# A change to a kernel

A Trainium2 kernel in raw Bass for eight cores. Each change is traced through the code before it is run; then its result is given, and at the end why.

## The inputs

From the reference program:

~~~python
D_MODEL = 2048
BATCH = 2
SEQ = 4096
DEPTH = 1
N_HEADS_MOBA = 8
HEAD_DIM_MOBA = 128
MOBA_BLOCK = 256
MOBA_TOPK = 3
MOBA_Q_CHUNK = 32
N_HEADS_RET = 8
HEAD_DIM_RET_QK = 128
HEAD_DIM_RET_V = 256
RET_CHUNK = 128
ROPE_BASE = 10000.0
N_GROUPS = 4
EXPERTS_PER_GROUP = 8
N_EXPERTS = N_GROUPS * EXPERTS_PER_GROUP
EXPERT_TOPK = 2
D_EXPERT = 512
RMS_EPS = 1e-6
GN_EPS = 1e-6
NEG_BIG = -1e30
W_MOBA = N_HEADS_MOBA * HEAD_DIM_MOBA
W_RET_QK = N_HEADS_RET * HEAD_DIM_RET_QK
W_RET_V = N_HEADS_RET * HEAD_DIM_RET_V
IN_SIZES = (W_MOBA, W_MOBA, W_MOBA, W_RET_QK, W_RET_QK, W_RET_V, W_RET_V, D_MODEL, D_MODEL)
N_IN = sum(IN_SIZES)
kernel_name = "hybrid_moba_retention_hmoe_block"
def setup_inputs(seed: int = 0) -> dict:
    key = jax.random.key(seed)
    ks = jax.random.split(key, 16)
    f = jnp.float32
    n = jax.random.normal
    return {
        "x": n(ks[0], (BATCH, SEQ, D_MODEL), f),
        "norm_mix_w": 1.0 + 0.05 * n(ks[1], (DEPTH, D_MODEL), f),
        "w_in": n(ks[2], (DEPTH, D_MODEL, N_IN), f) * D_MODEL ** -0.5,
        "ret_gn_w": 1.0 + 0.05 * n(ks[3], (DEPTH, W_RET_V), f),
        "w_branch_moba": n(ks[4], (DEPTH, W_MOBA, D_MODEL), f) * W_MOBA ** -0.5,
        "w_branch_ret": n(ks[5], (DEPTH, W_RET_V, D_MODEL), f) * W_RET_V ** -0.5,
        "w_out": n(ks[6], (DEPTH, D_MODEL, D_MODEL), f) * D_MODEL ** -0.5,
        "norm_ffn_w": 1.0 + 0.05 * n(ks[7], (DEPTH, D_MODEL), f),
        "w_router_group": n(ks[8], (DEPTH, D_MODEL, N_GROUPS), f) * D_MODEL ** -0.5,
        "b_router_group": 0.01 * n(ks[9], (DEPTH, N_GROUPS), f),
        "w_router_expert": n(ks[10], (DEPTH, N_GROUPS, D_MODEL, EXPERTS_PER_GROUP), f) * D_MODEL ** -0.5,
        "b_router_expert": 0.01 * n(ks[11], (DEPTH, N_GROUPS, EXPERTS_PER_GROUP), f),
        "w_expert_gate": n(ks[12], (DEPTH, N_EXPERTS, D_MODEL, D_EXPERT), f) * D_MODEL ** -0.5,
        "w_expert_up": n(ks[13], (DEPTH, N_EXPERTS, D_MODEL, D_EXPERT), f) * D_MODEL ** -0.5,
        "w_expert_down": n(ks[14], (DEPTH, N_EXPERTS, D_EXPERT, D_MODEL), f) * D_EXPERT ** -0.5,
        "norm_final_w": 1.0 + 0.05 * n(ks[15], (D_MODEL,), f),
    }
~~~

## The kernel

This version passes the check below. Parts that the changes do not touch are left out, as marked.

~~~python
from contextlib import ExitStack
import numpy as np
import ml_dtypes
import concourse.bass as bass
import concourse.mybir as mybir
from concourse.bass_utils import run_bass_kernel_spmd
F32 = mybir.dt.float32
BF16 = mybir.dt.bfloat16
I32 = mybir.dt.int32
AF = mybir.ActivationFunctionType
ALU = mybir.AluOpType
D = 2048
NSLOT = 4096
NOWN = 1024
OWN0 = NSLOT - NOWN
NH = 8
NEXP = 32
DEXP = 512
SCALE = 128.0 ** -0.5
NEG = -30000.0
RMS_EPS = 1e-6
GN_EPS = 1e-6
NOV = 7
NWB = 8
NWE = 5
NBLK = 2 * NEXP + 2 * NOV
NCST = 76 + NBLK + NOV + 1 + 128 + 12
DECL = []
UNIQ = [0]
class Buf:
    __slots__ = ("name", "w", "r", "excl")
    def __init__(self, name, excl=False):
        self.name = name
        self.w = None
        self.r = {}
        self.excl = excl
class Sched:
    ENG = ("pe", "dve", "act", "pool", "sp")
    def __init__(self, nc):
        self.nc = nc
        self.eng = {"pe": nc.tensor, "dve": nc.vector, "act": nc.scalar,
                    "pool": nc.gpsimd, "sp": nc.sync}
        self.sem = {e: nc.alloc_semaphore("s_" + e) for e in self.ENG}
        self.cnt = {e: 0 for e in self.ENG}
        self.waited = {}
        self.dsem = {}
        self.dcnt = {}
        self.ninst = 0
    def _wait(self, x, tok):
        if tok is None:
            return
        if tok[0] == "dma":
            _, slot, val = tok
            key = (x, "dma", slot)
            if self.waited.get(key, 0) >= val:
                return
            self.eng[x].wait_ge(self.dsem[slot], val)
            self.waited[key] = val
        else:
            e, val = tok
            if e == x and x == "pe":
                return
            key = (x, e)
            if self.waited.get(key, 0) >= val:
                return
            self.eng[x].wait_ge(self.sem[e], val)
            self.waited[key] = val
    def _deps(self, x, reads, writes):
        for b in reads:
            self._wait(x, b.w)
            if b.excl:
                for t in b.r.values():
                    if t[0] != x:
                        self._wait(x, t)
        for b in writes:
            self._wait(x, b.w)
            for t in b.r.values():
                self._wait(x, t)
    @staticmethod
    def _commit(tok, reads, writes):
        k = tok[:-1]
        for b in reads:
            b.r[k] = tok
        for b in writes:
            b.w = tok
            b.r = {}
    def op(self, x, fn, reads=(), writes=()):
        self._deps(x, reads, writes)
        ins = fn(self.eng[x])
        self.cnt[x] += 1
        ins.then_inc(self.sem[x], 1)
        tok = (x, self.cnt[x])
        self._commit(tok, reads, writes)
        self.ninst += 1
        return tok
    def dma(self, q, slot, out, in_, reads=(), writes=()):
        if slot not in self.dsem:
            self.dsem[slot] = self.nc.alloc_semaphore("d_" + slot)
            self.dcnt[slot] = 0
        self._deps(q, reads, writes)
        ins = self.eng[q].dma_start(out=out, in_=in_)
        self.dcnt[slot] += 16
        ins.then_inc(self.dsem[slot], 16)
        tok = ("dma", slot, self.dcnt[slot])
        self._commit(tok, reads, writes)
        self.ninst += 1
        return tok
    def barrier(self):
        for x in self.ENG:
            for e in self.ENG:
                if self.cnt[e] > 0:
                    self._wait(x, (e, self.cnt[e]))
            for slot, v in self.dcnt.items():
                self._wait(x, ("dma", slot, v))
def build(upto="full", debug=False, nheads=NH):
    nc = bass.Bass("TRN2", target_bir_lowering=False)
    S = Sched(nc)
    DECL.clear()
    early = upto in ("p0", "p1")
    def din(name, shape, dt=F32):
        DECL.append(name)
        return nc.dram_tensor(name, list(shape), dt, kind="ExternalInput")
# ... lines 123 to 134 left out
    dmask_d = din("dmask", [128, 256], BF16).ap()
    if not early:
        wbm = din("wbm", [1024, D]).ap()
        wbr = din("wbr", [D, D]).ap()
        wout = din("wout", [D, D]).ap()
        wr36_d = din("wr36", [D, 36]).ap()
        br36_d = din("br36", [1, 36])
        weg = din("weg", [NEXP, D, DEXP]).ap()
        weu = din("weu", [NEXP, D, DEXP]).ap()
        wed = din("wed", [NEXP, DEXP, D]).ap()
        nw2_d = din("nw2", [1, D])
        cst_d = din("cst", [128, NCST]).ap()
        cstb_d = din("cstb", [128, 256], BF16).ap()
        out = nc.dram_tensor("out", [NOWN, D], F32, kind="ExternalOutput").ap()
    hT_scr = nc.dram_tensor("hT_scr", [8 * 128, 8192], BF16).ap()
    oy_scr = nc.dram_tensor("oy_scr", [3072, NOWN], BF16).ap()
    h_scr = nc.dram_tensor("h_scr", [OWN0, D], BF16).ap()
    b_hs = [Buf(f"hs{t}") for t in range(24)]
    b_scr = [Buf(f"scr{g}") for g in range(8)]
    b_oy = Buf("oy")
    if not early:
        MATS = (weg.rearrange("e (g p t) n -> e p g (t n)", p=128, t=2), weu.rearrange("e (g p t) n -> e p g (t n)", p=128, t=2),
                wed.rearrange("e (q p) n -> e p q n", p=128))
    dbg = {}
    pb = [nc.alloc_psum_tensor(f"pb{i}", [128, 512], F32) for i in range(8)]
    b_pb = [Buf(f"pb{i}", excl=True) for i in range(8)]
    def pbf(i):
        return pb[i][:, :].bitcast(BF16)
    def sb(name, shape, dt=F32):
        return nc.alloc_sbuf_tensor("s_" + name, list(shape), dt)
    ident = sb("ident", [128, 128], BF16); b_ident = Buf("ident")
    S.dma("sp", "c0_1", ident[:, :], ident_d[:, :], writes=[b_ident])
    def rms_tile(src_ap, b_src, junk, b_junk, st, b_st, j):
        S.op("act", lambda e: e.activation(out=junk[:, :], in_=src_ap, func=AF.Square,
                                           accum_out=st[:, 2 * j:2 * j + 1]),
             reads=[b_src], writes=[b_junk, b_st])
        S.op("act", lambda e: e.activation(out=st[:, 2 * j:2 * j + 1], in_=st[:, 2 * j:2 * j + 1],
                                           func=AF.Sqrt, scale=1.0 / D, bias=RMS_EPS),
             reads=[b_st], writes=[b_st])
        S.op("dve", lambda e: e.reciprocal(out=st[:, 2 * j + 1:2 * j + 2], in_=st[:, 2 * j:2 * j + 1]),
             reads=[b_st], writes=[b_st])
    tp_cnt = [0]
    def transpose_tile(hb, b_hb, dst_fn, b_dst_fn, banks=(0, 1, 2, 3, 4, 5, 6, 7)):
        for cq in range(4):
            bk = banks[tp_cnt[0] % len(banks)]
# ... lines 180 to 191 left out
    def tmp01(name, shape, dt=F32):
        UNIQ[0] += 1
        return es01.enter_context(nc.sbuf_tensor(f"t{UNIQ[0]}_" + name, list(shape), dt))
    arena = nc.alloc_sbuf_tensor("s_arena", [128, 49152], BF16)
    def aview(off, a, b):
        return arena[:, off:off + a * b].rearrange("p (a b) -> p a b", b=b)
    W1b = aview(30720, 16, 1152); b_W1 = [Buf(f"W1b{i}") for i in range(9)]
    hTg = [aview(8192 * i, 16, 512) for i in range(2)]
    PW = [aview(16384 + o_, n_, 256) for o_, n_ in ((0, 16), (4096, 16), (8192, 8), (10240, 16))]
    b_PW = [[Buf(f"PW{i}_{j}") for j in range(4)] for i in range(2)]
    PWK = [PW]
# ... lines 203 to 205 left out
    def load_w1(h):
        for col, wd, off in ((1024 + h * 128, 128, 128), (4096 + h * 128, 128, 384), (2048 + h * 128, 128, 512), (5120 + h * 256, 256, 640),
                             (h * 128, 128, 0), (3072 + h * 128, 128, 256), (7168 + h * 256, 256, 896)):
            S.dma("pool", f"wq{off}", W1b[:, :, off:off + wd], w_in[:, col:col + wd].rearrange("(c p) n -> p c n", p=128),
                  writes=b_W1[off // 128:(off + wd) // 128])
    def load_fc(fp):
        k = fp % 2
        s_ = slice(fp * 256, (fp + 1) * 256)
        for j, v in enumerate((w_in[:, 9216 + fp * 256:9216 + (fp + 1) * 256], w_in[:, 11264 + fp * 256:11264 + (fp + 1) * 256],
                               wbm[:, s_], wbr[:, s_])):
            S.dma("pool", f"fw{k}_{j}", PWK[k][j][:, :, :], v.rearrange("(c p) n -> p c n", p=128),
                  writes=[b_PW[k][j]] + (b_ring + b_tab if fp == 0 else []))
    load_w1(0)
    if True:
      with ExitStack() as es:
        def tmp(name, shape, dt=F32):
            UNIQ[0] += 1
            return es.enter_context(nc.sbuf_tensor(f"t{UNIQ[0]}_" + name, list(shape), dt))
# ... lines 224 to 227 left out
        b_c1 = Buf("c1")
        S.dma("sp", "c1_4", dT[:, :, :], dT_d[:, :, :], writes=[b_c1])
        S.dma("sp", "c1_5", cols[:, :, :], cols_d[:, :, :], writes=[b_c1])
        S.dma("sp", "c1_6", pmask[:, :, :], pmask_d[:, :, :], writes=[b_c1])
        S.dma("sp", "c1_7", selhot[:, :, :], selhot_d[:, :, :], writes=[b_c1])
        S.dma("sp", "c1_8", dmask[:, :], dmask_d[:, :], writes=[b_c1])
        S.dma("sp", "c1_9", gnwB[:, :], bass.AP(gnw_d, 0, [[0, 128], [1, D]]), writes=[b_c1])
        b_hTg = [[Buf(f"hTg{i}_{j}") for j in range(8)] for i in range(2)]
        rto = tmp("rto", [128, 2, NOWN]); b_rto = Buf("rto")
        S.dma("sp", "rto", rto[:, :, :], rot_d[:, :, :], writes=[b_rto])
        KT = tmp("KT", [128, NSLOT], BF16); b_KT = [Buf(f"KT{g}") for g in range(8)]
        V = tmp("V", [128, 32, 129], BF16); b_V = [Buf(f"V{g}") for g in range(8)]
        QT = tmp("QT", [128, NOWN], BF16); b_QT = Buf("QT")
        QRT = tmp("QRT", [128, NOWN], BF16); b_QRT = Buf("QRT")
        KRT = tmp("KRT", [128, NOWN], BF16); b_KRT = Buf("KRT")
        KZ = [tmp(f"KZ{i}", [128, 4, 128], BF16) for i in range(2)]; b_KZ = [Buf(f"KZ{i}") for i in range(2)]
# ... lines 244 to 254 left out
        PT = [N8[:, 3072:3584], N8[:, 3584:4096], tmp("PT2", [128, 512], BF16)[:, :]]; b_PT = [Buf(f"PT{i}") for i in range(3)]
# ... lines 256 to 268 left out
        AT = U16[:, 2048:4096].rearrange("p (a b) -> p a b", b=128)
# ... lines 270 to 277 left out
        hslot += [(x_[:, :, :].rearrange("p a b -> p (a b)"), bl_) for x_, bl_ in ((RVo, b_RVo), (SGo, b_SGo), (Rb, b_Rb))]
        S.op("pool", lambda e: e.memset(V[:, :, :], 1.0), writes=b_V)
        rc = [0]
        bkc = [0]
        def nb():
            bkc[0] += 1
            return bkc[0] % 4
        def rotary_evac(bk, dst_ap, b_dst, o0):
# ... lines 286 to 293 left out
            S.op("dve", lambda e: e.tensor_tensor(out=t2[r][64:128, :], in0=pb[bk][0:64, :], in1=rti[64:128, 1, :], op=ALU.mult),
                 reads=[b_pb[bk], b_rti], writes=[b_t2[r]])
            S.op("pool", lambda e: e.tensor_tensor(out=dst_ap, in0=t1[r][:, :], in1=t2[r][:, :], op=ALU.add),
                 reads=[b_t1[r], b_t2[r]], writes=[b_dst])
        def proj_fm(col, hti, b_hti):
            bk = nb()
            for c in range(16):
                S.op("pe", lambda e: e.matmul(pb[bk][:, :], lhsT=W1b[:, c, col:col + 128], rhs=hti[:, c, :],
                                              start=(c == 0), stop=(c == 15)),
                     reads=[b_W1[col // 128]] + b_hti, writes=[b_pb[bk]])
            return bk
        def retA(h):
            for n in range(8):
                cs = slice(n * 128, (n + 1) * 128)
                bk = nb()
                S.op("pe", lambda e: e.matmul(pb[bk][:, 0:128], lhsT=KRT[:, cs], rhs=QRT[:, cs], start=True, stop=True),
                     reads=[b_KRT, b_QRT], writes=[b_pb[bk]])
                S.op("dve", lambda e: e.tensor_tensor(out=STb8[:, n, :], in0=pb[bk][:, 0:128], in1=dT[:, h, :], op=ALU.mult),
                     reads=[b_pb[bk], b_c1], writes=[b_STb8[n]])
            for n in range(8):
                cs = slice(n * 128, (n + 1) * 128)
                r = n % 2
                bi_, bc_ = nb(), nb()
                S.op("pe", lambda e: e.matmul(pb[bc_][:, 0:256], lhsT=QRT[:, cs], rhs=Rb[:, n, :], start=True, stop=True),
                     reads=[b_QRT, b_Rb[n]], writes=[b_pb[bc_]])
                S.op("pe", lambda e: e.matmul(pb[bi_][:, 0:256], lhsT=STb8[:, n, :], rhs=RVo[:, n, :], start=True, stop=True),
                     reads=[b_STb8[n], b_RVo[n]], writes=[b_pb[bi_]])
                S.op("act", lambda e: e.activation(out=tcx[r][:, :], in_=pb[bc_][:, 0:256], func=AF.Copy, scale=cols[:, 0, h:h + 1]),
                     reads=[b_pb[bc_], b_c1], writes=[b_tcx[r]])
                S.op("dve", lambda e: e.tensor_tensor(out=osb8[:, n, :], in0=pb[bi_][:, 0:256], in1=tcx[r][:, :], op=ALU.add),
                     reads=[b_pb[bi_], b_tcx[r]], writes=[b_osb8[n]])
        def retB(h):
# ... lines 326 to 332 left out
            for n in range(8):
                S.op("dve", lambda e: e.tensor_scalar(out=osb8[:, n, :], in0=osb8[:, n, :], scalar1=gst8[:, n, 6:7],
                                                      scalar2=gst8[:, n, 9:10], op0=ALU.subtract, op1=ALU.mult),
                     reads=[b_osb8[n], b_gst8[n]], writes=[b_osb8[n]])
                S.op("pool", lambda e: e.tensor_tensor(out=yb8[:, n, :], in0=osb8[:, n, :], in1=SGo[:, n, :], op=ALU.mult),
                     reads=[b_osb8[n], b_SGo[n]], writes=[b_yb8[n]])
        def retC(h):
            for n in range(8):
                cs = slice(n * 128, (n + 1) * 128)
                tb = nb()
                tpv = pbf(tb)[:, 0:256].rearrange("p (a b) -> p a b", b=128)
                for k2 in range(2):
                    S.op("pe", lambda e: e.transpose(out=tpv[:, k2, :], in_=yb8[:, n, k2 * 128:(k2 + 1) * 128], identity=ident[:, :]),
                         reads=[b_yb8[n], b_ident], writes=[b_pb[tb]])
                S.op("act", lambda e: e.copy(out=YRTs[:, :, cs], in_=tpv), reads=[b_pb[tb]], writes=[b_YRTs])
            S.dma("sp", "yr", oy_scr[1024 + h * 256:1024 + (h + 1) * 256, :].rearrange("(k p) t -> p k t", p=128),
                  YRTs[:, :, :], reads=[b_YRTs], writes=[b_oy])
        def load_grp(g, gi):
            S.dma("sp", f"hl{gi}", hTg[gi].rearrange("p a b -> p (a b)"), hT_scr[g * 128:(g + 1) * 128, :],
                  reads=[b_scr[g]], writes=b_hTg[gi])
        def load_tab(h, g):
            S.dma("sp", f"tb{g % 2}", tab[g % 2].rearrange("p a b -> p (a b)"), rtab_d[h, g], writes=[b_tab[g % 2]])
        def load_htok(g):
            for tl in range(4):
                t = 4 * g + tl
                S.dma("sp", f"ht{t % 5}", ring[t % 5], h_scr[t * 128:(t + 1) * 128, :], reads=[b_hs[t]], writes=[b_ring[t % 5]])
        def hsl(h, t):
            if h > 0:
                return hslot[t % 5]
            return hslot[t % 8] if t < 24 else hslot[(t - 24) % 5]
        def p0_x(t):
            if t < 32:
                S.dma("sp", f"x{t % 2}", xst[t % 2], xs[t * 128:(t + 1) * 128, :], writes=b_xst[t % 2])
        def p0_a(t):
# ... lines 367 to 377 left out
            if t < 24:
                S.dma("sp", f"hk{t % 4}", h_scr[t * 128:(t + 1) * 128, :], hb, reads=b_hb, writes=[b_hs[t]])
            p0_x(t + 2)
        def p0_t(t):
# ... lines 382 to 397 left out
            if tl == 3:
                S.dma("pool", f"hs{gi}", hT_scr[g * 128:(g + 1) * 128, :], hTg[gi].rearrange("p a b -> p (a b)"), reads=b_hTg[gi], writes=[b_scr[g]])
        def amm(h, g):
            kz = g % 2
            for tl in range(4):
                t = 4 * g + tl
                hb, b_hb = hsl(h, t)
                for j in range(4):
                    S.op("pe", lambda e: e.matmul(pb[4 + j][:, :], lhsT=KZ[kz][:, tl, :], rhs=hb[:, 512 * j:512 * (j + 1)],
                                                  start=(t == 0), stop=(t == 23)),
                         reads=[b_KZ[kz]] + b_hb, writes=[b_pb[4 + j]])
        def past_vrk(h, g, tl, gi):
# ... lines 410 to 433 left out
            S.op("act", lambda e: e.copy(out=V[:, t - 1:t + 1, 0:128], in_=pv_[:, :, 128:256]), reads=[b_pb[bk]], writes=[b_V[g]])
            S.op("pool", lambda e: e.tensor_tensor(out=KZ[kp][:, tl - 1:tl + 1, :], in0=t1v, in1=t2v, op=ALU.add),
                 reads=[b_t1[r], b_t2[r]], writes=[b_KZ[kp]])
        def own_v(h, g, tl, gi):
# ... lines 438 to 452 left out
            S.op("act", lambda e: e.activation(out=sil[si][:, :], in_=pb[bk2][:, 0:256], func=AF.Silu), reads=[b_pb[bk2]], writes=[b_sil[si]])
            S.op("pool", lambda e: e.tensor_tensor(out=SGo[:, n, :], in0=sil[si][:, :], in1=gnwB[:, h * 256:(h + 1) * 256], op=ALU.mult),
                 reads=[b_sil[si], b_c1], writes=[b_SGo[n]])
        def a_evict():
            for j in range(4):
                if j % 2 == 0:
                    S.op("act", lambda e: e.copy(out=Abf[:, 512 * j:512 * j + 512], in_=pb[4 + j][:, :]), reads=[b_pb[4 + j]], writes=[b_osb8[j]])
                else:
                    S.op("dve", lambda e: e.tensor_copy(out=Abf[:, 512 * j:512 * j + 512], in_=pb[4 + j][:, :]), reads=[b_pb[4 + j]], writes=[b_osb8[j]])
# ... lines 462 to 474 left out
        def r_mm():
            bk = nb()
            for c in range(16):
                S.op("pe", lambda e: e.matmul(pb[bk][:, 0:256], lhsT=AT[:, c, :], rhs=W1b[:, c, 640:896], start=(c == 0), stop=(c == 15)),
                     reads=b_osb8[4 + 2 * (c // 8):6 + 2 * (c // 8)] + b_W1[5:7], writes=[b_pb[bk]])
            S.op("dve", lambda e: e.tensor_copy(out=Rst[0][:, :], in_=pb[bk][:, 0:256]), reads=[b_pb[bk]], writes=[b_R[0]])
        def kz_own(h, g):
            gi = g % 2
            tb = nb()
            tpv = pbf(tb)[:, 0:512].rearrange("p (a b) -> p a b", b=128)
            for tl in range(4):
                o_ = (g - 6) * 512 + tl * 128
                S.op("pe", lambda e: e.transpose(out=tpv[:, tl, :], in_=KRT[:, o_:o_ + 128], identity=ident[:, :]),
                     reads=[b_KRT, b_ident], writes=[b_pb[tb]])
            S.op("act", lambda e: e.activation(out=KZ[gi][:, :, :], in_=tpv, func=AF.Copy, scale=cols[:, 1, h:h + 1]),
                 reads=[b_pb[tb], b_c1], writes=[b_KZ[gi]])
        def u_mm(g):
            gi = g % 2
            for tl in range(4 if g == 6 else 3):
                n = (g - 6) * 4 + tl
                S.op("pe", lambda e: e.matmul(pb[4 + n // 2][:, 256 * (n % 2):256 * (n % 2) + 256], lhsT=KZ[gi][:, tl, :], rhs=RVo[:, n, :],
                                              start=True, stop=True),
                     reads=[b_KZ[gi], b_RVo[n]], writes=[b_pb[4 + n // 2]])
        def chain(h, n0, n1):
            for n in range(n0, n1):
                S.op("dve", lambda e: e.tensor_copy(out=Rb[:, n, :], in_=Rst[n % 2][:, :]), reads=[b_R[n % 2]], writes=[b_Rb[n]])
                if n < 7:
                    S.op("dve", lambda e: e.scalar_tensor_tensor(out=Rst[(n + 1) % 2][:, :], in0=Rst[n % 2][:, :], scalar=cols[:, 2, h:h + 1],
                                                                 in1=pb[4 + n // 2][:, 256 * (n % 2):256 * (n % 2) + 256], op0=ALU.mult, op1=ALU.add),
                         reads=[b_pb[4 + n // 2], b_c1, b_R[n % 2]], writes=[b_R[(n + 1) % 2]])
# ... lines 505 to 527 left out
        def gate2(h):
            for qt in range(8):
                qs = slice(qt * 128, (qt + 1) * 128)
                tb = nb()
                S.op("pe", lambda e: e.transpose(out=pbf(tb)[:, 0:128], in_=selbp8[:, qt, :], identity=ident[:, :]),
                     reads=[b_selbp8[qt], b_ident], writes=[b_pb[tb]])
                S.op("act", lambda e: e.copy(out=maskT[0:16, qs], in_=pbf(tb)[0:16, 0:128]), reads=[b_pb[tb]], writes=[b_maskT])
        vb = [0]
        trc = [0]
        late = []
        p0_x(0)
        p0_x(1)
        load_tab(0, 0)
        for t in range(4):
            p0_a(t)
            p0_t(t)
        for h in range(nheads):
            order = list(range(8)) if h in (0, nheads - 1) else [0, 1, 2, 6, 3, 4, 5, 7]
            ga = 7 if h < nheads - 1 else 6
            pa = None
            for pos, g in enumerate(order):
                own = g >= 6
                gi = pos % 2
                if h > 0 and 1 <= pos < 7:
                    load_grp(order[pos + 1], (pos + 1) % 2)
                if g + 1 < 6:
                    load_tab(h, g + 1)
                gs_ = slice(g * 512, (g + 1) * 512)
                o0 = (g - 6) * 512
                pre = h == 0 and g < 7
                if pre:
                    p0_a(4 * g + 4)
                bk = proj_fm(128, hTg[gi], b_hTg[gi])
                S.op("act", lambda e: e.copy(out=KT[:, gs_], in_=pb[bk][:, :]), reads=[b_pb[bk]], writes=[b_KT[g]])
                S.op("dve", lambda e: e.tensor_reduce(out=kms[:, 2 * g:2 * g + 2],
                                                      in_=pb[bk][:, :].rearrange("p (a b) -> p a b", b=256),
                                                      axis=mybir.AxisListType.X, op=ALU.add),
                     reads=[b_pb[bk]], writes=[b_kms])
                while late:
                    late.pop(0)()
                if pa is not None:
                    amm(h, pa)
                pa = None if own else g
                if g == ga:
                    a_evict()
                if h > 0 and g < 6:
                    load_htok(g)
                if h > 0 and pos in (1, 2, 3):
                    (retA, retB, retC)[pos - 1](h - 1)
                if own:
# ... lines 578 to 583 left out
                    if g == 7:
                        if h == 0:
                            S.op("pool", lambda e: e.memset(N8[:, :], 0.0), writes=[b_nw1, b_maskT, b_OATs] + b_selbp8 + b_PT[0:2])
                        gate1(h)
                    if g == ga:
# ... lines 589 to 601 left out
                        if tl == 1 and g == 7:
                            gate2(h)
                        if tl == 1 and g == 7 and ga == 7:
                            u_mm(6)
                            chain(h, 0, 4)
                        if tl == 2 and (g == 7 or ga == 6 or h == 0):
                            kz_own(h, g)
                    else:
                        past_vrk(h, g, tl, gi)
                    if pre:
                        p0_t(4 * g + 4 + tl)
            u_mm(7)
            chain(h, 4, 8)
            if h + 1 < nheads:
                load_grp(0, 0)
                load_grp(1, 1)
                load_tab(h + 1, 0)
            if h + 1 == nheads:
                retA(h)
            if h + 1 < nheads:
                load_w1(h + 1)
            else:
                if not early:
                    load_fc(0)
                retB(h)
            stbanks = (0, 1, 6)
            stc = [0]
            obanks = (2, 3, 6, 7)
            qkc = [0]
            for P in range(2):
                items = []
                for kt in range(24):
                    items.append(dict(kt=kt, q0=512 * P, w=512, mask=("sel", kt // 2),
                                      pv=[(128 * a_, obanks[a_], False) for a_ in range(4)]))
                for qb in range(2):
                    i = 2 * P + qb
                    oa_, ob_ = obanks[2 * qb], obanks[2 * qb + 1]
                    for kt in range(24, 24 + 2 * i):
                        items.append(dict(kt=kt, q0=256 * i, w=256, mask=("sel", kt // 2), pv=[(0, oa_, False), (128, ob_, False)]))
                    items.append(dict(kt=24 + 2 * i, q0=256 * i, w=256, mask=("dm",), pv=[(0, oa_, True), (128, ob_, False)]))
                    items.append(dict(kt=24 + 2 * i + 1, q0=256 * i + 128, w=128, mask=("dm",), pv=[(0, ob_, True)]))
                first = {ob: True for ob in obanks}
                def emit_qk(it):
# ... lines 645 to 662 left out
                def emit_pv(it):
                    kt, pi = it["kt"], it["pi"]
                    g_ = kt // 4
                    for pc, ob, last in it["pv"]:
                        S.op("pe", lambda e: e.matmul(pb[ob][:, 0:129], lhsT=PT[pi][:, pc:pc + 128], rhs=V[:, kt, :],
                                                      start=first[ob], stop=last),
                             reads=[b_PT[pi], b_V[g_]], writes=[b_pb[ob]])
                        first[ob] = False
# ... lines 671 to 690 left out
                def outp(P=P, h=h):
                    for a_ in range(4):
                        qt = 4 * P + a_
                        ri = a_
                        tb = 4 + trc[0] % 2
                        trc[0] += 1
                        S.op("pe", lambda e: e.transpose(out=pbf(tb)[:, 0:128], in_=OAt[ri][:, :], identity=ident[:, :]),
                             reads=[b_OAt[ri], b_ident], writes=[b_pb[tb]])
                        S.op("act", lambda e: e.copy(out=OATs[:, qt * 128:(qt + 1) * 128], in_=pbf(tb)[:, 0:128]),
                             reads=[b_pb[tb]], writes=[b_OATs])
                    if P == 1:
                        S.dma("sp", "oa", oy_scr[h * 128:(h + 1) * 128, :], OATs[:, :], reads=[b_OATs], writes=[b_oy])
                late.append(outp)
        while late:
            late.pop(0)()
        retC(nheads - 1)
        S.barrier()
    b_Wbf = [Buf(f"Wbf{i}") for i in range(NWB)]
    b_xres = [Buf(f"xres{t}") for t in range(8)]
    sig_f = AF.Sigmoid
    if True:
        bufA = nc.alloc_sbuf_tensor("s_bufA", [128, 16, NOWN], BF16)
        nc_mix = bufA
        Wob0 = nc.alloc_sbuf_tensor("s_Wbf2", [128, 8192], BF16)[:, :]
        def load_wo(cg, ap, b_):
            S.dma("pool", f"wg{WOS[cg]}", ap.rearrange("p (c n) -> p c n", n=512), wout[:, cg * 512:(cg + 1) * 512].rearrange("(c p) n -> p c n", p=128),
                  writes=[b_])
        WOS = (2, 3, 4, 2)
        b_mixT = [Buf(f"mixT{i}") for i in range(2)]
        with ExitStack() as es:
            def tmp(name, shape, dt=F32):
                UNIQ[0] += 1
                return es.enter_context(nc.sbuf_tensor(f"t{UNIQ[0]}_" + name, list(shape), dt))
            OAT = tmp("OAT", [128, 8, NOWN], BF16); YRT = tmp("YRT", [128, 16, NOWN], BF16); b_OA = Buf("OA"); b_YR = [Buf("YR0"), Buf("YR1")]
            mixT = nc_mix; b_hTo = [Buf("hTo0"), Buf("hTo1")]
            S.dma("sp", "oal", OAT[:, :, :], oy_scr[0:1024, :].rearrange("(k p) t -> p k t", p=128), reads=[b_oy], writes=[b_OA])
            for k8 in range(2):
                S.dma("sp", f"yrl{k8}", YRT[:, 8 * k8:8 * k8 + 8, :],
                      oy_scr[1024 + 1024 * k8:2048 + 1024 * k8, :].rearrange("(k p) t -> p k t", p=128), reads=[b_oy], writes=[b_YR[k8]])
            w1f = arena[:, 30720:49152]
            PWK.append([aview(30720 + o_, n_, 256) for o_, n_ in ((0, 16), (4096, 16), (8192, 8), (10240, 16))])
            sg = [w1f[:, 14336 + 1024 * i:15360 + 1024 * i].bitcast(F32) for i in range(4)]; b_sg = [Buf(f"sg{i}") for i in range(4)]
            tt = [tmp(f"tt{i}", [128, 512]) for i in range(4)]; b_tt = [Buf(f"tt{i}") for i in range(4)]
            for fc in range(16):
                k = (fc // 2) % 2
                co = (fc % 2) * 128
                Wg1, Wg2, Wm, Wr = PWK[k]
                if fc % 2 == 0 and fc + 2 < 16:
                    load_fc(fc // 2 + 1)
                if fc == 12:
                    load_wo(0, Wob0, b_Wbf[2])
                for th in range(2):
                    base = 4 * th
                    for j, W_ in ((0, Wg1), (1, Wg2)):
                        for c in range(16):
                            S.op("pe", lambda e: e.matmul(pb[base + j][:, :], lhsT=W_[:, c, co:co + 128], rhs=hTg[th][:, c, :],
                                                          start=(c == 0), stop=(c == 15)),
                                 reads=[b_PW[k][j], b_hTo[th]], writes=[b_pb[base + j]])
                for th in range(2):
                    ts_ = slice(th * 512, (th + 1) * 512)
                    st_ = th
                    base = 4 * th
                    for c in range(8):
                        S.op("pe", lambda e: e.matmul(pb[base + 2][:, :], lhsT=Wm[:, c, co:co + 128], rhs=OAT[:, c, ts_], start=(c == 0), stop=(c == 7)),
                             reads=[b_PW[k][2], b_OA], writes=[b_pb[base + 2]])
                    for c in range(16):
                        S.op("pe", lambda e: e.matmul(pb[base + 3][:, :], lhsT=Wr[:, c, co:co + 128], rhs=YRT[:, c, ts_], start=(c == 0), stop=(c == 15)),
                             reads=[b_PW[k][3], b_YR[c // 8]], writes=[b_pb[base + 3]])
                    i0, i1 = 2 * st_, 2 * st_ + 1
                    S.op("act", lambda e: e.activation(out=sg[i0], in_=pb[base][:, :], func=sig_f), reads=[b_pb[base]], writes=[b_sg[i0]])
                    S.op("act", lambda e: e.activation(out=sg[i1], in_=pb[base + 1][:, :], func=sig_f), reads=[b_pb[base + 1]], writes=[b_sg[i1]])
                    S.op("dve", lambda e: e.tensor_tensor(out=tt[i0][:, :], in0=pb[base + 2][:, :], in1=sg[i0], op=ALU.mult),
                         reads=[b_pb[base + 2], b_sg[i0]], writes=[b_tt[i0]])
                    S.op("dve", lambda e: e.tensor_tensor(out=tt[i1][:, :], in0=pb[base + 3][:, :], in1=sg[i1], op=ALU.mult),
                         reads=[b_pb[base + 3], b_sg[i1]], writes=[b_tt[i1]])
                    S.op("pool", lambda e: e.tensor_tensor(out=mixT[:, fc, ts_], in0=tt[i0][:, :], in1=tt[i1][:, :], op=ALU.add),
                         reads=[b_tt[i0], b_tt[i1]], writes=[b_mixT[th]])
            S.barrier()
        x_scr = nc.dram_tensor("x_scr", [NOWN, D], F32).ap()
        h2_scr = nc.dram_tensor("h2_scr", [NOWN, D], BF16).ap()
        y_scr = nc.dram_tensor("y_scr", [2 * NOWN, D], F32).ap()
        b_xsc = [Buf(f"xsc{t}") for t in range(8)]
        b_h2 = [Buf(f"h2_{t}") for t in range(8)]
        Wbf = [bufA[:, 8 * i:8 * i + 8, :].rearrange("p a b -> p (a b)") for i in range(2)]
        Wbf += [Wob0] + [arena[:, 32768 + 8192 * i:40960 + 8192 * i] for i in range(2)]
        NB = NBLK
        b_ovq = [[Buf(f"ovq{i}_{q}") for q in range(8)] for i in range(NWB)]
        idx_t = nc.alloc_sbuf_tensor("s_gidx", [128, NB], I32); oidx_t = nc.alloc_sbuf_tensor("s_oidx", [128, NB], I32)
        wcol = nc.alloc_sbuf_tensor("s_wcol", [128, NB], F32); ovr8 = nc.alloc_sbuf_tensor("s_ovr8", [128, 8 * NOV], I32)
        ovr4 = nc.alloc_sbuf_tensor("s_ovr4", [128, 4 * NOV], I32)
        b_idx = Buf("idx"); b_wcol = Buf("wcol"); b_ovr = Buf("ovr")
        steps = []
        ovn = 0
        for e_ in range(NEXP):
            steps.append(("m", e_))
            if (e_ + 1) * NOV // NEXP > ovn:
                steps.append(("o", ovn))
                ovn += 1
        assert ovn == NOV
        SORD = [3, 4, 2, 0, 1] + list(range(NWE, NWB))
        SLOT = [SORD[i % NWB] for i in range(3 * len(steps))]
        def load_at(j, k):
            si, m = divmod(j, 3)
            kind, v = steps[si]
            if kind == "o":
                load_ov(v, m, k)
                return
            parts = 4 if m == 2 else 8
            S.dma("pool", f"wg{k}", Wbf[k].rearrange("p (g x) -> p g x", g=parts), MATS[m][v], writes=[b_Wbf[k]] + alias[k])
        alias = {k: [] for k in range(NWB)}
        xres = arena[:, 0:32768].bitcast(F32).rearrange("p (a b) -> p a b", b=D)
        for i in range(NWB - NWE):
            Wbf.append(xres[:, 2 * i:2 * i + 2, :].rearrange("p a b -> p (a b)").bitcast(BF16))
            alias[NWE + i] = [b_xres[2 * i], b_xres[2 * i + 1]]
        es_c = ExitStack()
        def ctmp(name, shape, dt=F32):
            UNIQ[0] += 1
            return es_c.enter_context(nc.sbuf_tensor(f"t{UNIQ[0]}_" + name, list(shape), dt))
        wr36s = ctmp("wr36s", [128, 16, 36]); wr36b = ctmp("wr36b", [128, 16, 36], BF16); b_wr36 = Buf("wr36")
        brB = ctmp("brB", [128, 36]); b_brB = Buf("brB")
        nw2B = ctmp("nw2B", [128, D]); b_nw2B = Buf("nw2B")
        cst = ctmp("cst", [128, NCST]); b_cst = Buf("cst")
        cstb = ctmp("cstb", [128, 256], BF16); b_cstb = Buf("cstb")
        with ExitStack() as es:
            def tmp(name, shape, dt=F32):
                UNIQ[0] += 1
                return es.enter_context(nc.sbuf_tensor(f"t{UNIQ[0]}_" + name, list(shape), dt))
            for t in range(8):
                S.dma("sp", f"xr{t}", xres[:, t, :], xs[OWN0 + t * 128:OWN0 + (t + 1) * 128, :], writes=[b_xres[t]])
            S.dma("sp", "wr36", wr36s[:, :, :].rearrange("p (g t) n -> p g (t n)", t=2),
                  wr36_d.rearrange("(g p t) n -> p g (t n)", p=128, t=2), writes=[b_wr36])
            S.dma("sp", "brB", brB[:, :], bass.AP(br36_d, 0, [[0, 128], [1, 36]]), writes=[b_brB])
            S.dma("sp", "nw2B", nw2B[:, :], bass.AP(nw2_d, 0, [[0, 128], [1, D]]), writes=[b_nw2B])
            S.dma("sp", "cst", cst[:, :], cst_d[:, :], writes=[b_cst])
            S.dma("sp", "cstb", cstb[:, :], cstb_d[:, :], writes=[b_cstb])
            S.op("dve", lambda e: e.tensor_copy(out=wr36b[:, :, :], in_=wr36s[:, :, :]), reads=[b_wr36], writes=[b_wr36])
            bc_ = [0]
            for cg in (1, 2):
                load_wo(cg, Wbf[WOS[cg]], b_Wbf[WOS[cg]])
            for cg in range(4):
                if cg == 1:
                    load_wo(3, Wbf[2], b_Wbf[2])
                if cg >= 2:
                    load_at(cg - 2, SLOT[cg - 2])
                Wo = Wbf[WOS[cg]].rearrange("p (c n) -> p c n", n=512)
                for t in range(8):
                    bk = bc_[0] % 8
                    bc_[0] += 1
                    for c in range(16):
                        S.op("pe", lambda e: e.matmul(pb[bk][:, :], lhsT=mixT[:, c, t * 128:(t + 1) * 128], rhs=Wo[:, c, :],
                                                      start=(c == 0), stop=(c == 15)),
                             reads=[b_Wbf[WOS[cg]]] + b_mixT, writes=[b_pb[bk]])
                    S.op("dve", lambda e: e.tensor_tensor(out=xres[:, t, cg * 512:(cg + 1) * 512], in0=pb[bk][:, :],
                                                          in1=xres[:, t, cg * 512:(cg + 1) * 512], op=ALU.add),
                         reads=[b_pb[bk], b_xres[t]], writes=[b_xres[t]])
            S.barrier()
    OVW = (weg.rearrange("e (g p t) n -> (e g p) (t n)", p=128, t=2), weu.rearrange("e (g p t) n -> (e g p) (t n)", p=128, t=2),
           wed.rearrange("e (q p) n -> (e q p) n", p=128))
    BCR = {}
    def bc_reg(bound):
        if bound not in BCR:
            BCR[bound] = nc.gpsimd.alloc_register(f"bc{bound}")
            nc.gpsimd.reg_mov(BCR[bound], bound)
        return BCR[bound]
    def idma(slot, reads, writes, bound, **kw):
        if slot not in S.dsem:
            S.dsem[slot] = nc.alloc_semaphore("d_" + slot)
            S.dcnt[slot] = 0
        S._deps("pool", reads, writes)
        if S.dcnt[slot]:
            S._wait("pool", ("dma", slot, S.dcnt[slot]))
        ins = nc.gpsimd.indirect_dma_start(bounds_check=bc_reg(bound), oob_is_err=False, **kw)
        S.dcnt[slot] += 16
        ins.then_inc(S.dsem[slot], 16)
        S._commit(("dma", slot, S.dcnt[slot]), reads, writes)
    def load_ov(s, m, k):
        parts, w = (4, 2048) if m == 2 else (8, 1024)
        ix = ovr4 if m == 2 else ovr8
        for q in range(parts):
            idma(f"ov{m}_{q}", [b_ovr], [b_Wbf[k]] + alias[k] if q == 0 else [],
                 out=Wbf[k][:, w * q:w * (q + 1)], out_offset=None,
                 in_=OVW[m], in_offset=bass.IndirectOffsetOnAxis(ap=ix[:, parts * s + q:parts * s + q + 1], axis=0),
                 bound=NEXP * 128 * parts - 1)
            b_ovq[k][q].w = ("dma", f"ov{m}_{q}", S.dcnt[f"ov{m}_{q}"])
    for j in range(2, NWE):
        load_at(j, SLOT[j])
    with ExitStack() as es:
        def tmp(name, shape, dt=F32):
            UNIQ[0] += 1
            return es.enter_context(nc.sbuf_tensor(f"t{UNIQ[0]}_" + name, list(shape), dt))
# ... lines 881 to 898 left out
        def n2_b(t):
            hk = t % 2
            transpose_tile(hb[hk], b_hb[hk], lambda cq: h2T[hk][:, 4 * cq:4 * cq + 4, :],
                           lambda cq: b_h2T[hk][cq], banks=(0, 1, 2, 3, 4, 5))
            rb_ = (6, 7)[t % 2]
            for c in range(16):
                S.op("pe", lambda e: e.matmul(pb[rb_][:, 0:36], lhsT=h2T[hk][:, c, :], rhs=wr36b[:, c, :],
                                              start=(c == 0), stop=(c == 15)),
                     reads=[b_h2T[hk][c // 4], b_wr36], writes=[b_pb[rb_]])
            S.op("dve", lambda e: e.tensor_tensor(out=Ls[:, t, :], in0=pb[rb_][:, 0:36], in1=brB[:, :], op=ALU.add),
                 reads=[b_pb[rb_], b_brB], writes=[b_L])
# ... lines 910 to 916 left out
        AX = mybir.AxisListType.X
# ... lines 918 to 921 left out
        POS = tmp("POS", [128, 8, 32]); b_POS = Buf("POS")
        NE = tmp("NE", [128, 8, 32]); b_NE = Buf("NE")
        OVT = tmp("OVT", [128, NOV, 32]); b_OVT = Buf("OVT")
        OVI = tmp("OVI", [128, NOV, 12]); ovp = tmp("ovp", [128, 2, NOV]); b_OVI = Buf("OVI")
        sm = tmp("sm", [128, 24, 8]); b_sm = Buf("sm")
        def vop(fn, reads=(), writes=(), eng="dve"):
            S.op(eng, fn, reads=reads, writes=writes)
        def bl(ap, n):
            return ap.unsqueeze(2).to_broadcast([128, 8, n])
        def bm(ap, n):
            return ap.unsqueeze(1).to_broadcast([128, 8, n])
# ... lines 933 to 946 left out
        def v_(fn, eng="dve", extra=()):
            S.op(eng, fn, reads=rl + list(extra), writes=[b_R, b_sm])
        def argmax_onehot(src, n, wts, m_out, oh_out, tmp_):
            v_(lambda e: e.tensor_reduce(out=m_out, in_=src, axis=AX, op=ALU.max))
            v_(lambda e: e.tensor_tensor(out=tmp_, in0=src, in1=bl(m_out, n), op=ALU.is_equal))
            v_(lambda e: e.tensor_tensor(out=tmp_, in0=tmp_, in1=bm(wts, n), op=ALU.mult))
            v_(lambda e: e.tensor_reduce(out=sm[:, 23, :], in_=tmp_, axis=AX, op=ALU.max))
            v_(lambda e: e.tensor_tensor(out=oh_out, in0=tmp_, in1=bl(sm[:, 23, :], n), op=ALU.is_equal))
# ... lines 955 to 1043 left out
        OHL = hb[0][:, :].rearrange("p (a b) -> p a b", b=128); b_OHL = b_hb[0]
        EQ = tmp("EQ", [128, 16, NB], BF16); b_EQ = Buf("EQ")
# ... lines 1046 to 1066 left out
        LL = junk[:, :].bitcast(F32)[:, 0:5 * NB]; b_LL = b_junk
# ... lines 1068 to 1083 left out
    with ExitStack() as es:
        def tmp(name, shape, dt=F32):
            UNIQ[0] += 1
            return es.enter_context(nc.sbuf_tensor(f"t{UNIQ[0]}_" + name, list(shape), dt))
        NXG = 4
        NY = 5
        Xg = [tmp(f"Xg{i}", [128, D], BF16) for i in range(NXG)]; b_Xg = [Buf(f"Xg{i}") for i in range(NXG)]
        XT = [tmp(f"XT{i}", [128, 16, 128], BF16) for i in range(2)]; b_XT = [[Buf(f"XT{i}_{j}") for j in range(2)] for i in range(2)]
# ... lines 1092 to 1105 left out
        NU = len(units)
        NS = len(steps)
        xl = [0]
        def gather(u):
            if u >= NU:
                return
            b = units[u][1]
            i = u % NXG
            idma(f"gx{i}", [b_idx] + b_h2, [b_Xg[i]], out=Xg[i][:, :], out_offset=None, in_=h2_scr[:, :],
                 in_offset=bass.IndirectOffsetOnAxis(ap=idx_t[:, b:b + 1], axis=0), bound=NOWN - 1)
# ... lines 1116 to 1128 left out
        def gateup(u):
            i = u % 2
            kg, ku, kd = SLOT[3 * units[u][0]:3 * units[u][0] + 3]
            for kk, bk in ((kg, 2 + 2 * i), (ku, 3 + 2 * i)):
                wv = Wbf[kk].rearrange("p (c n) -> p c n", n=512)
                for c in range(16):
                    S.op("pe", lambda e: e.matmul(pb[bk][:, :], lhsT=XT[i][:, c, :], rhs=wv[:, c, :], start=(c == 0), stop=(c == 15)),
                         reads=[b_XT[i][c // 8], b_Wbf[kk]] + b_ovq[kk], writes=[b_pb[bk]])
            S.op("act", lambda e: e.activation(out=silt[i][:, :], in_=pb[2 + 2 * i][:, :], func=AF.Silu),
                 reads=[b_pb[2 + 2 * i]], writes=[b_silt[i]])
            S.op("dve", lambda e: e.tensor_tensor(out=actb[i][:, :], in0=pb[3 + 2 * i][:, :], in1=silt[i][:, :], op=ALU.mult),
                 reads=[b_pb[3 + 2 * i], b_silt[i]], writes=[b_actb[i]])
        def turn(u):
            i = u % 2
            bk = 2 + 2 * i
            tp4 = pbf(bk)[:, 0:512].rearrange("p (a b) -> p a b", b=128)
            for q in range(4):
                S.op("pe", lambda e: e.transpose(out=tp4[:, q, :], in_=actb[i][:, q * 128:(q + 1) * 128], identity=ident[:, :]),
                     reads=[b_actb[i], b_ident], writes=[b_pb[bk]])
            S.op("act", lambda e: e.copy(out=actT[i][:, :, :], in_=tp4), reads=[b_pb[bk]], writes=[b_actT[i]])
# ... lines 1149 to 1173 left out
        def refill(j):
            if j + NWB < 3 * NS:
                load_at(j + NWB, SLOT[j + NWB])
            else:
                xload(SLOT[j])
        def xload(k):
            for half in range(2):
                t = xl[0]
                if t >= 8:
                    return
                xl[0] += 1
                xslots.append(k)
                ap = Wbf[k].bitcast(F32)[:, half * D:(half + 1) * D]
                bx = Buf(f"xf{t}")
                S.dma("sp", f"xf{t}", ap, x_scr[t * 128:(t + 1) * 128, :], reads=[b_xsc[t]], writes=[b_Wbf[k], bx] if half == 0 else [bx])
                xfin[t] = (ap, bx)
# ... lines 1190 to 1206 left out
    with ExitStack() as es:
        def tmp(name, shape, dt=F32):
            UNIQ[0] += 1
            return es.enter_context(nc.sbuf_tensor(f"t{UNIQ[0]}_" + name, list(shape), dt))
# ... lines 1211 to 1219 left out
        def fin_load(t):
            k = t % nf
            k1 = k
            S.dma("sp", f"fy{k}", y0[k], y_scr[t * 128:(t + 1) * 128, :], writes=[b_y0[k]])
            S.dma("act", f"fz{k1}", y1[k1], y_scr[NOWN + t * 128:NOWN + (t + 1) * 128, :], writes=[b_y1[k1]])
# ... lines 1225 to 1339 left out
_NC_CACHE = {}
def kernel(**inputs):
    in_maps = make_in_maps(**inputs)
    if "full" not in _NC_CACHE:
        _NC_CACHE["full"] = build("full")[0]
    nc = _NC_CACHE["full"]
    res = run_bass_kernel_spmd(nc, in_maps, core_ids=list(range(8)))
    outp = np.zeros((2, 4096, D), np.float32)
    for c in range(8):
        b, qi = divmod(c, 4)
        outp[b, qi * 1024:(qi + 1) * 1024] = res.results[c]["out"]
    return outp
~~~

## The check

Each version is built for the chip and then run in the instruction-level simulator with its race detector on. The run must end, and the outputs must be finite and agree with the reference within bounds. A version can fail by a data race, a semaphore race, a deadlock, NaN or inf, wrong values, a read of memory that it has not written, or a refusal by the build. The simulator fills memory that was never written with NaN and refuses most reads of bytes that still belong to an earlier tile.

## Change 1, to the kernel above

~~~diff
--- before.py
+++ after.py
@@ -153,8 +153,20 @@
     b_scr = [Buf(f"scr{g}") for g in range(8)]
     b_oy = Buf("oy")
     if not early:
+        pcw = nc.dram_tensor("pcw", [NEXP, 128, 8192], BF16).ap()
         MATS = (weg.rearrange("e (g p t) n -> e p g (t n)", p=128, t=2), weu.rearrange("e (g p t) n -> e p g (t n)", p=128, t=2),
                 wed.rearrange("e (q p) n -> e p q n", p=128))
+    b_pc = [Buf(f"pc{i}") for i in range(NEXP)]
+    pcn = [0]
+    def precast():
+        e_ = pcn[0]
+        if e_ >= NEXP:
+            return
+        pcn[0] += 1
+        slot = f"pc{e_ % 4}"
+        if slot in S.dcnt:
+            S._wait("pool", ("dma", slot, S.dcnt[slot]))
+        S.dma("pool", slot, pcw[e_].rearrange("p (q n) -> p q n", n=2048), MATS[2][e_], writes=[b_pc[e_]])
     dbg = {}
     pb = [nc.alloc_psum_tensor(f"pb{i}", [128, 512], F32) for i in range(8)]
     b_pb = [Buf(f"pb{i}", excl=True) for i in range(8)]
@@ -552,6 +564,8 @@
                     load_grp(order[pos + 1], (pos + 1) % 2)
                 if g + 1 < 6:
                     load_tab(h, g + 1)
+                if g in (4, 6):
+                    precast()
                 gs_ = slice(g * 512, (g + 1) * 512)
                 o0 = (g - 6) * 512
                 pre = h == 0 and g < 7
@@ -620,6 +634,8 @@
                 retA(h)
             if h + 1 < nheads:
                 load_w1(h + 1)
+                precast()
+                precast()
             else:
                 if not early:
                     load_fc(0)
@@ -737,6 +753,8 @@
                 Wg1, Wg2, Wm, Wr = PWK[k]
                 if fc % 2 == 0 and fc + 2 < 16:
                     load_fc(fc // 2 + 1)
+                if fc % 2 == 1:
+                    precast()
                 if fc == 12:
                     load_wo(0, Wob0, b_Wbf[2])
                 for th in range(2):
@@ -794,6 +812,9 @@
             kind, v = steps[si]
             if kind == "o":
                 load_ov(v, m, k)
+                return
+            if m == 2:
+                S.dma("sp", f"wl{k}", Wbf[k], pcw[v], reads=[b_pc[v]], writes=[b_Wbf[k]] + alias[k])
                 return
             parts = 4 if m == 2 else 8
             S.dma("pool", f"wg{k}", Wbf[k].rearrange("p (g x) -> p g x", g=parts), MATS[m][v], writes=[b_Wbf[k]] + alias[k])
~~~

### Trace

1. The diff, hunk by hunk.
   - Hunk 1 adds the DRAM tensor `pcw` [32, 128, 8192] BF16, the buffers `b_pc[0..31]`, the counter `pcn`, and `precast()`. That function issues a casting DRAM-to-DRAM DMA on pool, slots `pc0..pc3`.
   - Hunk 2 calls `precast()` in the head loop when `g in (4, 6)`.
   - Hunk 3 calls it twice after `load_w1(h + 1)`.
   - Hunk 4 calls it at every odd `fc`.
   - Hunk 5 makes `load_at` with `m == 2` and kind "m" read `pcw[v]` on sp, slot `wl{k}`, into `Wbf[k]`. The pool load through `wg{k}` then serves only m = 0 and 1.
   - Lines in n2_a, down, xpose, the routing and others are left out.

2. Hunk 1, legality. The DMA writes `pcw[e_].rearrange("p (q n) -> p q n", n=2048)`, shape [128, 4, 2048] BF16. Its source is `MATS[2][e_]`, shape [128, 4, 2048] F32. Source and destination dtypes differ, so it casts. The Trainium skill's DMA page ties a cast to SWDGE (GpSimd), and the queue here is "pool". Each run is 2048 elements, so 512 source runs of 8 KiB per DMA. Both sides have 128 as the slowest dimension, and each destination element is named once. No SBUF bytes are touched, so no space sum is needed. `MATS` and `pcw` exist for upto "full", where `early` is false.

3. Hunk 1, semaphores. Could two DMAs on one `pc` semaphore be in flight, so that a wait is met by mixed increments?
   - e_=0: "pc0" is not in `S.dcnt`, so no wait; count 16.
   - e_=4: `S._wait("pool", ("dma", "pc0", 16))`, then the issue; count 32.
   - e_=17: slot pc1 waits for 64, then count 80.
   - e_=31: slot pc3 waits for 112, then 128.

   The wait for the full count precedes every reuse, which is the one-in-flight rule of the DMA page. The four different slots have separate semaphores and write different `pcw[e_]` rows. Nothing is shared.

4. Hunks 2 to 4, counting the calls. Is every expert written before its read? Both orders, `[0..7]` and `[0,1,2,6,3,4,5,7]`, contain 4 and 6 once each. That gives 8 × 2 = 16 calls. The branch `if h + 1 < nheads` is taken for h = 0..6: 14 more, 30 in all.
   - h=0: e 0 and 1 in the loop, 2 and 3 after `load_w1(1)`.
   - h=3: e 12 to 15.
   - h=6: e 24 to 27.
   - h=7: e 28 and 29, with no tail pair.
   - fc=1 gives e 30, fc=3 gives e 31; fc=5 to 15 return at `if e_ >= NEXP`.

   All 32 are issued, under the same name `pcw` that hunk 5 reads.

5. Neighbours on pool. A precast can make pool wait for the DMA four earlier. That DMA reads only the input `wed`, writes only `pcw`, and has no tile dependency, so it finishes by itself. The following pool work (rotary adds, `load_w1`, `load_fc`) is delayed, not reordered. The Trainium skill warns that SWDGE descriptor writing stalls while VectorE holds the shared port, but that lock is released when the instruction ends. Only time is lost.

6. The barriers. At the end of the head phase `S.barrier()` waits for every slot at its count at that moment. The second `S.barrier()`, after the `fc` loop, waits again with pc0 to pc3 at 128 each: 32 DMAs over 4 slots, 8 × 16. Every engine, sp included, has `waited[(x, "dma", "pcN")] = 128` from there on.

7. Hunk 5, read of `pcw`. The first m=2 load is `load_at(2, SLOT[2])` in `for j in range(2, NWE)`, after the second barrier; during the `cg` loop only j=0 and 1 load, with m 0 and 1. For v=0, `reads=[b_pc[0]]` gives the token ("dma", "pc0", 16). It is elided because sp has already waited for 128, which is stronger. DRAM write and read are ordered for every v.

8. Hunk 5, layout and queue. The old load put `wed` row q*128+p at free offset q*2048 through "p (g x)" with g=4. The new path puts the same row at `pcw[e, p, q*2048:]`, and then copies [128, 8192] flat. Column positions agree. The values have been rounded to BF16 once, as before. Both sides are BF16, so sp does no cast. A partition row is 16 KiB and k is 16 engines, far below 65,535 descriptors each.

9. WAR on `Wbf[k]` now that another queue writes. At j=2, k = SORD[2] = 2, which held Wo for cg=3; the barrier closed those reads. At j=5, k=5, `alias[5] = [b_xres[0], b_xres[1]]` is in `writes`, so `_deps("sp", ...)` waits for their writers and readers. A middle case, slot k=3: j=0 (m=0, wg3), j=8 (m=2, `load_at(8)` is v=2, if that step is an "m"). sp waits `b_Wbf[3].w` = the wg3 token and the PE token in `b_Wbf[3].r`. `(0+1)*7//32` is 0, and the first "o" follows e_=4, so step 2 is indeed "m" with v=2. At j=16, m=1, step 5 is ("o", 0), so `load_ov` writes slot 3.

10. Suspicion: in `load_ov` only q=0 carries the dependencies on `Wbf[k]`, and q=1 to 7 have `writes=[]`. Is the earlier sp write of slot 3 still covered? The q=0 call has `[b_Wbf[k]] + alias[k]`, so pool waits on the wl3 token and on the PE reader recorded by then. The pool sequencer performs that wait before it issues q=0, and q=1 to 7 follow it in its stream. That covers WAW and WAR for all parts. It did not depend on the old write being on pool.

11. The reverse: sp overwriting a slot filled by `load_ov`. `b_Wbf[k].w` names only the q=0 token. In `gateup`, `reads=[..., b_Wbf[kk]] + b_ovq[kk]` makes PE wait for all q, and the PE token sits in `b_Wbf[kk].r`. sp waits that PE token, so every part has landed. For an "o" slot read by `down`, the reading lines are left out; but an "o" step at m=2 still takes `load_ov` and is then overwritten through the same `b_Wbf` record, so its cover depends on tokens, not on the queue.

12. Semaphore reuse of `wl{k}` and `wg{k}`. Slot k advances by 8 per reload, and 8 mod 3 is 2, so m cycles 0, 2, 1 and wl{k} is used every third reload. Between two uses, wg{k} or ov loads wait for the wl{k} token (`b_Wbf[k].w`), and the next sp write waits in turn for that load or its readers. So the first wl{k} count is complete before the next is issued. The same chain orders wg{k} around a wl{k}: sp waits wg, pool waits wl.

13. Deadlock. sp can now stall behind PE reading `Wbf[k]`, holding later sp stores or `xload`. Each `_wait` names a token of an instruction already emitted, so following the emission order always makes progress; no wait points forward. `xload` on sp keeps its own `b_Wbf[k]` dependency.

14. Semaphore number. The change adds 12: pc0 to pc3 and wl0 to wl7. The printed names come to roughly 110 (for example 20 for `ov`, 8 each for `wg`, `xr`, `xf`, `fw`), so 12 more, even with some tens hidden, stay below the 256 on the core, of which some are reserved.

15. Weighing. No fault was found. The riskiest new access is the sp read of `pcw[v]` whose explicit wait is elided; the second `S.barrier()`, with each pc slot at 128, closes it. Next is the queue change on `Wbf[k]`, closed by `writes=[b_Wbf[k]] + alias[k]`. The forecast is a pass, with the residue in the lines left out.

Verdict before the run: it passes the check (chance of passing: 90 in 100).

### Result

The version passed the check.

## Why change 1 passed

A near version produced NaN or inf:

~~~text
NonfiniteError: pcw has 1048576 nan elements, 100%
~~~

From that version to this one:

~~~diff
--- before.py
+++ after.py
@@ -565,5 +565,5 @@
                 if g + 1 < 6:
                     load_tab(h, g + 1)
-                if g == 6:
+                if g in (4, 6):
                     precast()
                 gs_ = slice(g * 512, (g + 1) * 512)
~~~

The place most easily broken is the call count. `precast()` converts one expert per call, so 32 calls must come before the loads that read `pcw[v]`.

`if g in (4, 6):` gives 2 calls in each of 8 heads, 16 in all. The pair after `load_w1(h + 1)` adds 14 for h = 0 to 6, making 30. The odd `fc` offer 8 more: fc=1 and fc=3 write experts 30 and 31, and the other six return at `if e_ >= NEXP`.

With `if g == 6:` the near version has 8 + 14 + 8 = 30 calls, so experts 30 and 31 are never converted. `b_pc[30].w` stays None, `_wait` returns at once, and the sp load copies unwritten DRAM. The message fits: 128 × 8192 = 1,048,576 elements, one whole slab, 100% NaN; likely expert 30, read first. That unwritten memory reads as NaN comes from the check's statement; the count comes from the code.

Order is safe too: the barrier after the `fc` loop waits for all four `pc` slots at 128, before the first `pcw` read. The new sp overwrites of `Wbf[k]` are covered by `writes=[b_Wbf[k]] + alias[k]`.

The trace in hindsight. The forecast was right. Step 4 decided it: 16 + 14 = 30, then fc=1 and fc=3, under the same name that is read. Steps 6 and 7 supply the order.

Step 12 is false in "wl{k} is used every third reload": slot 4 at j=17 is m=2 of the ("o", 0) step, which goes to `load_ov`, so `wl4` is not used there. The ordering chain still holds. Step 14's "roughly 110" is an estimate that leaves out hidden names. Step 11 rested partly on the left-out `down`. The result settles these doubts for the build and the simulator; a chip run is not run.

To carry over. When a preparation step is spread over several call sites with a counter, add up the calls over all loops and compare with the number of slabs read later: a buffer record with no writer makes the reader wait for nothing.
